# A change to a kernel

A Trainium2 kernel in Tile. Each change is traced through the code before it is run; then its result is given, and at the end why.

## The inputs

From the reference program:

~~~python
D_MODEL = 1024
BATCH = 1
SEQ = 1024
DEPTH = 1
MIX_WIDTH = D_MODEL
HGRN_WIDTH = MIX_WIDTH // 2
HGRN_HEADS = 4
HGRN_HEAD_DIM = HGRN_WIDTH // HGRN_HEADS
CONV_WIDTH = MIX_WIDTH - HGRN_WIDTH
CONV_GROUPS = 8
CONV_K = 3
FFN_CONV_K = 3
D_FF = 2816
CHUNK = 64
EPS = 1e-6
IN_COLS = 4 * HGRN_WIDTH + 3 * CONV_WIDTH
kernel_name = "hgrn2_shortconv_parallel_hybrid"
_drawn_inputs = setup_inputs
def setup_inputs(seed: int = 0) -> dict:
    key = jax.random.key(seed)
    ks = jax.random.split(key, 14)
    f32 = jnp.float32
    def gain(k, shape):
        return 1.0 + 0.05 * jax.random.normal(k, shape, f32)
    return {
        "x": jax.random.normal(ks[0], (BATCH, SEQ, D_MODEL), f32),
        "lb_param": jax.random.normal(ks[1], (DEPTH, HGRN_WIDTH), f32),
        "w_in": jax.random.normal(ks[2], (DEPTH, D_MODEL, IN_COLS), f32) * D_MODEL ** -0.5,
        "w_out": jax.random.normal(ks[3], (DEPTH, MIX_WIDTH, D_MODEL), f32) * MIX_WIDTH ** -0.5,
        "conv_w": jax.random.normal(ks[4], (DEPTH, CONV_K, CONV_WIDTH), f32) * CONV_K ** -0.5,
        "ffn_w_up": jax.random.normal(ks[5], (DEPTH, D_MODEL, 2 * D_FF), f32) * D_MODEL ** -0.5,
        "ffn_conv_w": jax.random.normal(ks[6], (DEPTH, FFN_CONV_K, 2 * D_FF), f32) * FFN_CONV_K ** -0.5,
        "ffn_w_down": jax.random.normal(ks[7], (DEPTH, D_FF, D_MODEL), f32) * D_FF ** -0.5,
        "hgrn_norm_g": gain(ks[8], (DEPTH, HGRN_WIDTH)),
        "pre_mix_g": gain(ks[9], (DEPTH, D_MODEL)),
        "post_mix_g": gain(ks[10], (DEPTH, D_MODEL)),
        "pre_ffn_g": gain(ks[11], (DEPTH, D_MODEL)),
        "post_ffn_g": gain(ks[12], (DEPTH, D_MODEL)),
    }
def setup_inputs(seed=0):
    import zlib
    import numpy as np
    out = dict(_drawn_inputs(seed))
    spreads = {}
    factors = {'hgrn_norm_g': 2.737}
    for name, (base, spread) in spreads.items():
        noise = np.random.default_rng([zlib.crc32(name.encode()), seed]).standard_normal(out[name].shape)
        drawn = base * np.exp(spread * noise) if base else spread * noise
        out[name] = __import__('jax').numpy.asarray(drawn.astype(out[name].dtype))
    for name, factor in factors.items():
        out[name] = (out[name] * factor).astype(out[name].dtype)
    return out
~~~

## The kernel

This version passes the check below. Parts that the changes do not touch are left out, as marked.

~~~python
from collections import deque
from contextlib import ExitStack
import numpy as np
import concourse.bass as bass
import concourse.tile as tile
from concourse import mybir
from concourse._compat import with_exitstack
F32 = mybir.dt.float32
F32R = mybir.dt.float32r
I32 = mybir.dt.int32
U8 = mybir.dt.uint8
AF = mybir.ActivationFunctionType
ALU = mybir.AluOpType
P = 128
D = 1024
T = 1024
TH = 512
NH = 2
KD = D // P
H = 4
C = 128
NC_H = TH // C
FF = 2816
NF = FF // P
NG = NF // 2
KH = KD // 2
EPS = 1e-6
LEVELS = (1, 2, 4, 8, 16, 32, 64)
X = 8 * C
WARM = 9
V_LB, V_HG, V_PRE, V_PREF, V_CONV, V_FCONV = 0, 4, 8, 16, 24, 36
V_N = V_FCONV + 3 * 2 * NF
N_MASK = C + C * len(LEVELS)
@with_exitstack
def decoder_kernel(ctx: ExitStack, tc: tile.TileContext, x, xT, w_sq, w_cv, w_out, w_up, w_dn,
                   vecs, post_g, ident_d, masks_d, out):
    nc = tc.nc
    PSUM = bass.MemoryType.PSUM
    cp = ctx.enter_context(tc.tile_pool(name="const", bufs=1))
    scope1, scope_m, scope_z, scope2 = ExitStack(), ExitStack(), ExitStack(), ExitStack()
    hp = ctx.enter_context(tc.tile_pool(name="halves", bufs=1))
    zp = scope1.enter_context(tc.tile_pool(name="z", bufs=1))
    wp = scope1.enter_context(tc.tile_pool(name="w", bufs=3))
    mp = scope_m.enter_context(tc.tile_pool(name="rows", bufs=1, side="right"))
    zh = scope_z.enter_context(tc.tile_pool(name="z_early", bufs=1, side="right"))
    ap = scope2.enter_context(tc.tile_pool(name="act", bufs=1, side="right"))
    dp = ctx.enter_context(tc.tile_pool(name="scratch", bufs=1, space=bass.MemoryType.DRAM))
    scope_ps = ExitStack()
    ps_mm = scope_ps.enter_context(tc.tile_pool(name="ps_mm", bufs=4, space=PSUM))
    ps_ax = scope_ps.enter_context(tc.tile_pool(name="ps_ax", bufs=4, space=PSUM))
    vec = cp.tile([P, V_N], F32, name="vec")
    ones = cp.tile([P, P], F32, name="ones")
    ident = cp.tile([P, P], F32, name="ident")
    m_diag = zp.tile([P, C], U8, name="m_diag")
    m_lev = zp.tile([P, len(LEVELS), 2, H, 64], U8, name="m_lev")
    conv_halo = zp.tile([P, 4, 2], F32, name="conv_halo")
    warm = cp.tile([P, 1], F32, name="warm")
    nc.scalar.dma_start(vec[:], vecs)
    nc.vector.memset(ones[:], 1.0)
    neg = cp.tile([P, KH], F32, name="neg")
    nc.vector.tensor_scalar(neg[:], vec[:, V_PREF : V_PREF + KH], -1.0, None, ALU.mult)
    nc.scalar.activation(warm[:], ones[:, 0:1], AF.Exp)
    ones_r = zp.tile([P, P], F32R, name="ones_r")
    nc.vector.tensor_copy(ones_r[:], ones[:])
    pw = ps_ax.tile([P, P], F32, tag="ax", name="pw")
    for _ in range(WARM):
        nc.tensor.matmul(pw[:], ones[:], ones[:], start=True, stop=True)
    x1_d = dp.tile([NH, NC_H, P, D], F32, name="x1_d")
    a1_d = dp.tile([P, KD, TH], F32, name="a1_d")
    s_d = dp.tile([P, 7, NG, TH], F32, name="s_d")
    f_d = dp.tile([NF, P, 2, TH], F32, name="f_d")
    def vcol(i):
        return vec[:, i : i + 1]
    def cv(name, dt=F32, shape=(P, TH)):
        return ap.tile(list(shape), dt, tag="cv", bufs=5, name=name)
    def hslot(name):
        return hp.tile([P, TH], F32R, tag="h", bufs=16, name=name)
    def mslot(name):
        return mp.tile([P, D], F32, tag="m", bufs=4, name=name)
    def xslot(name):
        return ap.tile([P, TH], F32, tag="x", bufs=4, name=name)
    smalls = [mp]
    def small(name, n=4):
        return smalls[0].tile([P, n], F32, tag="small", bufs=24, name=name)
    def aux(name, shape=(P, TH)):
        return ps_ax.tile(list(shape), F32, tag="ax", name=name)
    def post_gain(i, pool):
        t = pool.tile([P, D], F32, tag="pg", bufs=1, name=f"pg{i}")
        nc.sync.dma_start(t[:], post_g[i].partition_broadcast(P))
        return t
    def split(src, hi, lo):
        nc.scalar.copy(hi, src)
        nc.vector.tensor_tensor(lo, src, hi.bitcast(F32), ALU.subtract)
    def load_w(src, shape, name, pieces=1, queue=None, gains=None):
        raw = wp.tile(list(shape), F32, tag="wraw", bufs=3, name=f"r_{name}")
        hi = wp.tile(list(shape), F32R, tag="whi", name=f"h_{name}")
        lo = wp.tile(list(shape), F32R, tag="wlo", name=f"l_{name}")
# ... lines 98 to 113 left out
        return hi, lo
    def rstd(ssq, n, name, more=None):
        w = ssq.shape[1]
        t = small(f"rt_{name}", 2 * w)
        r = small(f"rs_{name}", w)
        v, u, y = t[:, :w], t[:, w:], r[:]
        a2 = 8.0 / 3.0
        nc.vector.tensor_scalar(v, ssq, a2**4 / n, a2**4 * EPS, ALU.mult, ALU.add)
        if more is not None:
            nc.vector.scalar_tensor_tensor(v, more, a2**4 / n, v, ALU.mult, ALU.add)
        nc.vector.tensor_scalar(y.bitcast(I32), v.bitcast(I32), -0.5, float(0x5F3759DF), ALU.mult, ALU.add)
        for i in range(2):
            nc.vector.scalar_tensor_tensor(u, y, a2 ** (-2 * i), y, ALU.mult, ALU.mult)
            nc.vector.tensor_tensor(u, u, v, ALU.mult)
            nc.vector.scalar_tensor_tensor(u, u, -10.0 / 3.0, u, ALU.add, ALU.mult)
            nc.vector.scalar_tensor_tensor(y, u, 5.0, y, ALU.add, ALU.mult)
        return r
    fill = deque()
    def tick(n=1):
        for _ in range(n):
            if fill:
                fill.popleft()()
    def mm3_fm(ps, whi, wlo, ahi, alo, first, last, more=False):
        nc.tensor.matmul(ps, whi, ahi, start=first, stop=False, skip_group_check=more)
        nc.tensor.matmul(ps, whi, alo, start=False, stop=False, skip_group_check=more)
        nc.tensor.matmul(ps, wlo, ahi, start=False, stop=last, skip_group_check=more)
    def mm3_tm(ps, ahi, alo, whi, wlo, first, last, more=False):
        nc.tensor.matmul(ps, ahi, whi, start=first, stop=False, skip_group_check=more)
        nc.tensor.matmul(ps, ahi, wlo, start=False, stop=False, skip_group_check=more)
        nc.tensor.matmul(ps, alo, whi, start=False, stop=last, skip_group_check=more)
    def gemm_tile(src, act, name):
        whi, wlo = load_w(src, (P, KD, P), name)
        ps = ps_mm.tile([P, TH], F32, tag="mm", name=f"p_{name}")
        for k in range(KD):
            mm3_fm(ps[:], whi[:, k, :], wlo[:, k, :], act[k][0], act[k][1], k == 0, k == KD - 1)
        return ps
    def gemm_quad(src, act, name, token_major, groups, order=None, pieces=1, rate=1, hooks=None, queue=None,
                  gains=None):
        order = order or list(range(len(act)))
        pss = [ps_mm.tile([P, TH], F32, tag="mm", name=f"p_{name}_{j}") for j in range(4)]
        ws, i0 = {}, 0
        for gi, n in enumerate(groups):
            ks = range(i0, i0 + n)
            for i in ks:
                if i // 2 not in ws:
                    ws[i // 2] = load_w(src[order[i] // 2], (P, 2, TH), f"{name}_{i // 2}", pieces,
                                         queue if i == 0 else None, (gains or {}).get(order[i] // 2))
            for j in range(4):
                for i in ks:
                    whi, wlo = (w[:, i % 2, :] for w in ws[i // 2])
                    js = slice(j * P, (j + 1) * P)
                    ahi, alo = act[order[i]]
                    first, last = i == 0, i == len(act) - 1
                    if token_major:
                        mm3_tm(pss[j][:], ahi[:, js], alo[:, js], whi, wlo, first, last)
                    else:
                        mm3_fm(pss[j][:], whi[:, js], wlo[:, js], ahi, alo, first, last)
                if (i0 + n) % 2 == 0 and j % (4 // rate) == 4 // rate - 1:
                    tick()
            i0 += n
            if hooks and gi in hooks:
                hooks[gi]()
        return pss
    PAIRS = (2, 2, 2, 2)
    def zt(tag, shape, dt=F32, bufs=1, name=None):
        pool = zh if tag in ("S", "F", "UW") else zp
        return pool.tile(list(shape), dt, tag=tag, bufs=bufs, name=name or tag)
    lbt = zp.tile([P, 4, H], F32, name="lbt")
    lbp = vec[:, V_LB : V_LB + H]
    e_, s_, lb, oml = (lbt[:, i, :] for i in range(4))
    nc.vector.tensor_tensor(e_, lbp, lbp, ALU.subtract)
    nc.scalar.activation(e_, e_, AF.Exp)
    nc.vector.reciprocal(s_, e_)
    nc.vector.tensor_tensor(s_, s_, e_, ALU.mult)
    nc.vector.tensor_tensor(lb, s_, s_, ALU.subtract)
    nc.vector.tensor_scalar(oml, lb, -1.0, 1.0, ALU.mult, ALU.add)
    S = zt("S", (P, 2, 8, C))
    nc.gpsimd.memset(S[:], 0.0)
    sums = []
    def make_h(hf):
        act = []
        for k in range(KD):
            xk = xslot(f"xT{hf}_{k}")
            nc.sync.dma_start(xk[:], xT[hf, :, k, :])
            hi, lo = hslot(f"hi{hf}_{k}"), hslot(f"lo{hf}_{k}")
            g = vcol(V_PRE + k)
            nc.scalar.mul(hi[:], xk[:], g)
            nc.vector.scalar_tensor_tensor(lo[:], xk[:], g, hi[:].bitcast(F32), ALU.mult, ALU.subtract)
            act.append((hi[:], lo[:]))
            if hf == 0:
                yield act
                if k == 0:
                    acc = cv("acc")
                    nc.scalar.square(acc[:], xk[:])
                    sums.append(acc)
                else:
                    sq = cv(f"sq_{k}")
                    nc.scalar.square(sq[:], xk[:])
                    nc.vector.tensor_tensor(sums[0][:], sums[0][:], sq[:], ALU.add)
        yield act
    def stats_by_feature():
        pc = aux("pc", (P, NC_H))
        for c in range(NC_H):
            nc.tensor.matmul(pc[:, c : c + 1], sums[0][:, c * C : (c + 1) * C], ones[:, 0:1], start=True, stop=True)
        return rstd(pc[:], D, "x0")
    def stats(hf):
        ssq = small(f"ssx{hf}")
        for c in range(NC_H):
            xc = mslot(f"xs{hf}_{c}")
            nc.sync.dma_start(xc[:], x[hf, c])
            nc.scalar.activation(xc[:], xc[:], AF.Square, accum_out=ssq[:, c : c + 1])
        return rstd(ssq[:], D, f"x{hf}")
    def by_token(hf, r):
        pb = aux(f"pb{hf}", (P, NC_H, C))
        dg = cv(f"dg{hf}", shape=(P, NC_H, C))
        for c in range(NC_H):
            nc.vector.tensor_scalar(dg[:, c, :], ident[:], r[:, c : c + 1], None, ALU.mult)
            nc.tensor.matmul(pb[:, c, :], ones[:], dg[:, c, :], start=True, stop=True)
        rb = zt("rb", (P, TH), name=f"rb{hf}")
        nc.scalar.copy(rb[:], pb.rearrange("p c t -> p (c t)"))
        return rb
    def by_token_through_dram(hf, r):
        rd = dp.tile([NC_H, C], F32, name=f"rd{hf}")
        nc.sync.dma_start(rd.rearrange("c p -> p c"), r[:])
        rb = zt("rb", (P, TH), name=f"rb{hf}")
        nc.sync.dma_start(rb[:], rd.rearrange("c p -> (c p)").partition_broadcast(P))
        return rb
    def for_values(hf, r):
        rq = small(f"rq{hf}")
        nc.gpsimd.tensor_scalar(rq[:], r[:], float(P) ** -0.5, None, ALU.mult)
        return rq
    def evac_f(hf, pss, rb):
        F = zt("F", (P, 2, 8, C), name=f"F{hf}")
        UW = zt("UW", (P, 4, 8, C), name=f"UW{hf}")
        Fv = F.rearrange("p x (g j) t -> p x g j t", j=H)
        kv = UW.rearrange("p (x s) (g j) t -> p x s g j t", x=2, j=H)[:, :, 0]
        for j, ps in enumerate(pss):
            t = cv(f"tf{hf}_{j}")
            nc.vector.tensor_tensor(t[:], ps[:], rb[:], ALU.mult)
            tv = t.rearrange("p (g x t) -> p x g t", g=2, x=2)
            fj, kj = Fv[:, :, :, j, :], kv[:, :, :, j, :]
            nc.scalar.activation(fj, tv, AF.Sigmoid)
            nc.scalar.activation(kj, tv, AF.Sigmoid, scale=-1.0)
            nc.vector.tensor_scalar(fj, fj, oml[:, j : j + 1], lb[:, j : j + 1], ALU.mult, ALU.add)
            nc.vector.tensor_scalar(kj, kj, oml[:, j : j + 1], None, ALU.mult)
        return F, UW
    def evac_q(hf, pss, rb, UW):
        nc.scalar.activation(warm[:], ones[:, 0:1], AF.Silu)
        qv = UW.rearrange("p (x s) (g j) t -> p x s g j t", x=2, j=H)[:, :, 1]
        for j, ps in enumerate(pss):
            t = cv(f"tq{hf}_{j}")
            nc.vector.tensor_tensor(t[:], ps[:], rb[:], ALU.mult)
            nc.scalar.activation(qv[:, :, :, j, :], t.rearrange("p (g x t) -> p x g t", g=2, x=2), AF.Silu)
    def evac_v(hf, pss, rq):
        v = []
        for c, ps in enumerate(pss):
            t = zt("v", (P, TH), bufs=4, name=f"v{hf}_{c}")
            nc.scalar.mul(t[:], ps[:], rq[:, c : c + 1])
            v.append(t)
        return v
    def evac_g(hf, pss, r):
        gg = []
        for c, ps in enumerate(pss):
            t = zt("gg", (P, TH), bufs=4, name=f"gg{hf}_{c}")
            nc.scalar.activation(t[:], ps[:], AF.Silu, scale=r[:, c : c + 1])
            gg.append(t)
        return gg
    def score_steps(hf, F, UW):
        kq = {}
        def products(xi, g):
            gs = slice(g * H, (g + 1) * H)
            p = cv(f"kq{hf}_{xi}_{g}", shape=(P, H, C))
            nc.vector.tensor_tensor(p[:], UW[:, 2 * xi, gs, :], UW[:, 2 * xi + 1, gs, :], ALU.mult)
            hi = cv(f"kqh{hf}_{xi}_{g}", F32R, (P, H, C))
            lo = cv(f"kql{hf}_{xi}_{g}", F32R, (P, H, C))
            split(p[:], hi[:], lo[:])
            kq[xi, g] = hi, lo
        def diag(xi, g):
            gs = slice(g * H, (g + 1) * H)
            hi, lo = kq[xi, g]
            ps = aux(f"sd{hf}_{xi}_{g}", (P, H, C))
            nc.tensor.matmul(ps[:], ones_r[:], hi[:], start=True, stop=False)
            nc.tensor.matmul(ps[:], ones_r[:], lo[:], start=False, stop=True)
            nc.vector.copy_predicated(S[:, xi, gs, :], m_diag[:].unsqueeze(1).to_broadcast([P, H, C]), ps[:])
            if xi == 1:
                q = UW.rearrange("p (x s) g t -> p x s g t", x=2)[:, :, 1, gs, :]
                nc.vector.tensor_tensor(q, q, F[:, :, gs, :], ALU.mult)
        def view(t, width, offset, *dims):
            return bass.AP(tensor=t[:].tensor, offset=offset, ap=[[width, P], *[list(d) for d in dims]])
        lhss = {}
        def prepare(li, g):
            h = LEVELS[li]
            lhs = zt("lhs", (P, H, C), bufs=2, name=f"lhs{hf}_{li}_{g}")
            nc.scalar.copy(lhs.rearrange("p i (b two h) -> p (i b) two h", two=2, h=h),
                           view(UW, 4 * X, g * H * C, (2 * h, H * C // (2 * h)), (3 * X + h, 2), (1, h)))
            lhss[li, g] = lhs
# ... lines 310 to 329 left out
        def chain(*fs):
            def run():
                for f, *args in fs:
                    f(*args)
            return run
# ... lines 335 to 344 left out
    def chunk_steps(hf, F, UW, v, gg, ma):
        ma_hi, ma_lo = ma
        def make(c):
# ... lines 348 to 351 left out
            K, Q = UW[:, 2 * xi], UW[:, 2 * xi + 1]
            hs = [(j, g * H + j, slice(j * C, (j + 1) * C)) for j in range(H)]
            box = {}
            def scores():
                ps = aux(f"so{n}", (P, H, C))
                for j, ph, _ in hs:
                    nc.tensor.transpose(ps[:, j, :], S[:, 1, ph, :], ident[:])
                nc.scalar.copy(S[:, 1, g * H : (g + 1) * H, :], ps[:])
# ... lines 360 to 396 left out
            def finish():
                cs = slice(c * C, (c + 1) * C)
                pt = aux(f"mt{n}", (P, H, C))
                for j, _, js in hs:
                    nc.tensor.transpose(pt[:, j, :], box["mx"][:, js], ident[:])
                nc.scalar.copy(ma_hi[:, :, cs], pt[:])
                nc.vector.tensor_tensor(ma_lo[:, :, cs], pt[:], ma_hi[:, :, cs].bitcast(F32), ALU.subtract)
# ... lines 404 to 406 left out
    def z_conv(hf, act, rb, rates, at_end):
# ... lines 408 to 441 left out
        return res
    def normed(pss, nh, gain, ssq, ms, name):
        for c in range(NC_H):
            if nh == 0:
                ms.append(mslot(f"m_{name}_{c}"))
            ns = slice(nh * TH, (nh + 1) * TH)
            junk = cv(f"jk_{name}_{nh}_{c}")
            nc.scalar.activation(junk[:], pss[c][:], AF.Square, accum_out=ssq[:, 4 * nh + c : 4 * nh + c + 1])
            nc.vector.tensor_tensor(ms[c][:, ns], pss[c][:], gain[:, ns], ALU.mult)
    def out_proj(hf, mix, gain, hooks=None):
        ssq = small(f"ssm{hf}", 8)
        s1 = small(f"s1{hf}", 8)
        ms, rs, xs = [], {}, {}
        def scale():
            with tc.high_priority():
                rs[0] = rstd(ssq[:, 0:4], D, f"m{hf}", ssq[:, 4:8])
        def rows(c):
            xs[c] = []
            for nh in range(2):
                n = f"xr{hf}_{c}_{nh}"
                xs[c].append(xslot(n) if hf == 0 else zt(("v", "gg")[nh], (P, TH), bufs=4, name=n))
                nc.sync.dma_start(xs[c][nh][:], x[hf, c][:, nh * TH : (nh + 1) * TH])
        def residual(c):
            m = ms[c]
            if c not in xs:
                rows(c)
            for nh in range(2):
                ns = slice(nh * TH, (nh + 1) * TH)
                nc.vector.scalar_tensor_tensor(m[:, ns], m[:, ns], rs[0][:, c : c + 1], xs[c][nh][:], ALU.mult, ALU.add)
            nc.sync.dma_start(x1_d[hf, c], m[:])
            for i in range(2):
                junk = cv(f"j1{hf}_{c}_{i}")
                nc.scalar.activation(junk[:], m[:, i * TH : (i + 1) * TH], AF.Square,
                                     accum_out=s1[:, 4 * i + c : 4 * i + c + 1])
        def scale2():
            with tc.high_priority():
                rs[1] = rstd(s1[:, 0:4], D, f"n{hf}", s1[:, 4:8])
        def normalize(c):
            nc.vector.tensor_scalar(ms[c][:], ms[c][:], rs[1][:, c : c + 1], None, ALU.mult)
        for nh in range(2):
            if nh and hf:
                for c in range(NC_H):
                    rows(c)
            pss = gemm_quad(w_out[nh], mix, f"wo{hf}_{nh}", True, (2, 2, 4) if nh and hf else PAIRS, order=[4, 5, 6, 7, 0, 1, 2, 3],
                            gains={i: [vcol(V_HG + 2 * i), vcol(V_HG + 2 * i + 1)] for i in range(2)},
                            hooks=hooks if nh == 0 else None)
            normed(pss, nh, gain, ssq, ms, f"o{hf}")
        fill.extend([scale, *(lambda c=c: residual(c) for c in range(NC_H)), scale2,
                     *(lambda c=c: normalize(c) for c in range(NC_H))])
        return ms
    def transposed(ps, ms, k):
        for c in range(NC_H):
            nc.tensor.transpose(ps[:, c * C : (c + 1) * C], ms[c][:, k * P : (k + 1) * P], ident[:])
        return ps
    def make_a1(ms, act):
        for k in range(KD):
            pv = transposed(aux(f"ht_{k}")[:], ms, k)
            hi, lo = hslot(f"uhi_{k}"), hslot(f"ulo_{k}")
            g = vcol(V_PREF + k)
            raw = cv(f"a1_{k}")
            nc.scalar.mul(hi[:], pv, g)
            nc.scalar.mul(raw[:], pv, g)
            nc.vector.tensor_tensor(lo[:], raw[:], hi[:].bitcast(F32), ALU.subtract)
            nc.sync.dma_start(a1_d[:, k, :], raw[:])
            act.append((hi[:], lo[:]))
    hgen = make_h(0)
    act_a = next(hgen)
    class Lazy:
        def __len__(self):
            return KD
        def __getitem__(self, k):
            while len(act_a) <= k:
                next(hgen)
            return act_a[k]
    first = {}
    def scale_a():
        for _ in hgen:
            pass
        nc.sync.dma_start(ident[:], ident_d)
        with tc.high_priority():
            first["r"] = stats_by_feature()
    def scale_a_rows():
        with tc.high_priority():
            first["rows"] = by_token(0, first["r"])
    pss = gemm_quad(w_sq[0], Lazy(), "f0", False, (1, 1, 1, 1, 1, 1, 1, 1), pieces=2, queue=nc.scalar,
                    hooks={6: scale_a, 7: scale_a_rows})
    r0 = first["r"]
    rb0 = first["rows"]
    rq0 = for_values(0, r0)
    F0, UW0 = evac_f(0, pss, rb0)
    pss = gemm_quad(w_sq[1], act_a, "q0", False, PAIRS)
    evac_q(0, pss, rb0, UW0)
    for i in range(2):
        mf = xslot(f"mf{i}")
        nc.sync.dma_start(mf[:], masks_d[:, i * TH : (i + 1) * TH])
        mv = mf.rearrange("p (l x n) -> p l x n", x=2, n=64)
        if i == 0:
            nc.gpsimd.tensor_copy(m_diag[:], mf[:, 0:C])
        for l in range(1 - i, 4):
            nc.gpsimd.tensor_copy(m_lev[:, 4 * i + l - 1], mv[:, l].unsqueeze(2).to_broadcast([P, 2, H, 64]))
    def mixers(hf, act, F, UW, rb, rq, r, ma, conv_rates, at_end=None):
        fill.extend(score_steps(hf, F, UW))
        v = evac_v(hf, gemm_quad(w_sq[2], act, f"i{hf}", True, PAIRS, rate=2), rq)
        gg = evac_g(hf, gemm_quad(w_sq[3], act, f"g{hf}", True, PAIRS, rate=2), r)
        fill.extend(chunk_steps(hf, F, UW, v, gg, ma))
        mb = z_conv(hf, act, rb, conv_rates, at_end)
        return [(ma[0][:, j, :], ma[1][:, j, :]) for j in range(H)] + mb
    def ma_tiles(hf):
        return [zt(t, (P, H, TH), F32R, name=f"{t}{hf}") for t in ("mah", "mal")]
    act_b = []
    r1 = stats(1)
    mix_a = mixers(0, act_a, F0, UW0, rb0, rq0, r0, ma_tiles(0), (1, 1, 1, 1, 1, 1, 1, 1, 1, 1, 2, 2),
                   at_end=lambda: act_b.extend(list(make_h(1))[-1]))
    rb1 = by_token_through_dram(1, r1)
    rq1 = for_values(1, r1)
    pss = gemm_quad(w_sq[0], act_b, "f1", False, PAIRS)
    tick(len(fill))
    nc.gpsimd.memset(S[:, 1], 0.0)
    F1, UW1 = evac_f(1, pss, rb1)
    gain = post_gain(0, ap)
    x1a = out_proj(0, mix_a, gain)
    evac_q(1, gemm_quad(w_sq[1], act_b, "q1", False, PAIRS, rate=2), rb1, UW1)
    mix_b = mixers(1, act_b, F1, UW1, rb1, rq1, r1, ma_tiles(1), (1, 1, 1, 1, 1, 1, 1, 1, 2, 2, 2, 2))
    a1 = []
    x1b = out_proj(1, mix_b, gain, hooks={0: lambda: make_a1(x1a, a1), 1: lambda: tick(len(fill))})
    a_hi, a_lo = {}, {}
    def take(op, hi, lo):
        a_hi[op], a_lo[op] = hi, lo
    take(1, [a1[k][0] for k in range(KH)], [a1[k][1] for k in range(KH)])
    take(2, [a1[k + KH][0] for k in range(KH)], [a1[k + KH][1] for k in range(KH)])
    def product(ps, w, i, op, first=False):
        hi, lo = w
        for k in range(KH):
            mm3_fm(ps, hi[:, i, k], lo[:, i, k], a_hi[op][k], a_lo[op][k], first and k == 0, k == KH - 1, not first)
    order = [j + s * NG for j in range(NG) for s in range(2)]
    box = [{} for _ in order]
    AHEAD = 8
    ah_w = zh.tile([P, 2, 2, KH, P], F32, tag="F", name="ah_w")
    ah_x = zh.tile([P, 2, 2, 2, KH, P], F32R, tag="UW", name="ah_x")
    ah_f = zh.tile([P, 2, 2, TH], F32, tag="S", name="ah_f")
    def ahead(ns, keep):
        for i, n in enumerate(ns):
            nc.sync.dma_start(ah_w[:, i], w_up[order[n]][:, 0:2])
            split(ah_w[:, i], ah_x[:, i, 0], ah_x[:, i, 1])
        banks = [aux(f"pA{n}") for n in ns]
        to = [keep.get(n, ah_f[:, i]) for i, n in enumerate(ns)]
        for p, op in ((1, 1), (0, 2)):
            for i, n in enumerate(ns):
                product(banks[i][:], (ah_x[:, i, 0], ah_x[:, i, 1]), p, op, p == 1)
                nc.scalar.copy(to[i][:, p], banks[i][:])
                if p == 0 and n not in keep:
                    nc.sync.dma_start(f_d[n], to[i])
    for n in range(1, AHEAD - 1, 2):
        ahead((n, n + 1), {})
    tick(len(fill))
    scope1.close()
    scope_l, scope_a, scope_b = ExitStack(), ExitStack(), ExitStack()
    fp = scope_l.enter_context(tc.tile_pool(name="ffn", bufs=1, reuse_waits="tile"))
    pa, pb = [None], [None]
    def ft(tag, shape, name, bufs=1, dt=F32, pool=None):
        return (pool or fp).tile(list(shape), dt, tag=tag, bufs=bufs, name=name)
    def parts(src, tags, shape, name, bufs=1, pool=None):
        hi = ft(tags[0], shape, f"h{name}", bufs, F32R, pool)
        lo = ft(tags[1], shape, f"l{name}", bufs, F32R, pool)
        split(src, hi[:], lo[:])
        return hi, lo
    def load_up(n):
        w = ft("W", (P, 4, KH, P), f"w{n}", pool=pb[0] if n % 2 else fp)
        nc.sync.dma_start(w[:], w_up[order[n]])
        return w
    def two_banks(pool, name):
        return pool.tile([P, 2, TH], F32, tag="two", name=name)
    def marked(ps):
        nc.tensor.matmul(ps, a_hi[1][0][:, :P], a_hi[1][0], start=True, stop=True)
    def snap(ps, name):
        t = ft("s", (P, TH), name, 4, pool=pa[0])
        nc.scalar.copy(t[:], ps)
        return t
    def head_weights(n):
        b = box[n]
        w = b["w"] = load_up(n)
        b["x"] = parts(w[:, 0:2], ("xh", "xl"), (P, 2, KH, P), f"_x{n}", 2, pb[0])
    def head_1(n):
        b = box[n]
        g = b["g"] = two_banks(ps_g, f"pG{n}")
        product(g[:, 1], b["x"], 1, 1, True)
        nc.scalar.copy(g[:, 0], g[:, 1])
    def head_2(n):
        b = box[n]
        product(b["g"][:, 0], b.pop("x"), 0, 2)
    def take_back(n):
        t = box[n].pop("f", None)
        if t is None:
            t = ft("f", (P, 2, TH), f"f{n}", 2, pool=pb[0])
            nc.sync.dma_start(t[:], f_d[n])
        g = box[n]["g"] = two_banks(ps_g, f"pG{n}")
        if n < 2:
            marked(g[:, 0])
            marked(g[:, 1])
        nc.scalar.copy(g[:], t[:])
    def mid_weights(n):
        b = box[n]
        w = b["w"] = b.get("w") or load_up(n)
        t = ft("T", (P, 3, KH, P), f"t{n}")
        nc.vector.tensor_tensor(t[:, 1:3], w[:, 2:4], w[:, 1:3], ALU.subtract)
        nc.vector.tensor_tensor(t[:, 0], w[:, 3], t[:, 1], ALU.subtract)
        nc.vector.tensor_tensor(w[:, 2], w[:, 0], t[:, 0], ALU.subtract)
        b["t"] = parts(t[:], ("th", "tl"), (P, 3, KH, P), f"_t{n}")
    def mid(n):
        b = box[n]
        a = b["g"][:, 1]
        v = b["v"] = two_banks(ps_v, f"pV{n}")
        if n == 0:
            product(v[:, 1], b["t"], 1, 5, True)
        product(a, b["t"], 0, 6)
        s2 = snap(a, f"s2_{n}")
        if n:
            product(v[:, 1], b["t"], 1, 5, True)
        if n < 2:
            marked(v[:, 0])
        nc.vector.tensor_tensor(v[:, 0], v[:, 1], s2[:], ALU.add)
        product(a, b["t"], 2, 7)
        s3 = snap(a, f"s3_{n}")
        nc.vector.tensor_tensor(v[:, 1], v[:, 1], s3[:], ALU.add)
    def tail_weights(n):
        b = box[n]
        b["y"] = parts(b.pop("w")[:, 2:4], ("bh", "bl"), (P, 2, KH, P), f"_b{n}")
    def conv(ps, a, i):
        c = ps.rearrange("p x t -> p (x t)")
        wc = [vcol(V_FCONV + 3 * i + t) for t in range(3)]
        nc.scalar.mul(a[:], c, wc[2])
        nc.vector.scalar_tensor_tensor(a[:, 1:], c[:, : T - 1], wc[1], a[:, 1:], ALU.mult, ALU.add)
        nc.vector.scalar_tensor_tensor(a[:, 2:], c[:, : T - 2], wc[0], a[:, 2:], ALU.mult, ALU.add)
    def tail_1(n):
        b = box[n]
        product(b["g"][:, 1], b["y"], 0, 4)
        g = b["o"] = ft("ag", (P, T), f"g{n}", 3, pool=pa[0])
        conv(b.pop("g"), g, order[n])
        nc.scalar.activation(g[:], g[:], AF.Silu)
    def tail_2(n):
        b = box[n]
        product(b["v"][:, 0], b.pop("y"), 1, 3)
        v = ft("av", (P, T), f"v{n}", 2, pool=pa[0])
        conv(b.pop("v"), v, NF + order[n])
        g = b["o"]
        nc.vector.tensor_tensor(g[:], g[:], v[:], ALU.mult)
        if n % 2:
            down_operands(n // 2, box[n - 1].pop("o"), b.pop("o"))
    def down_operands(j, g0, g1):
        a11, a21, a12, a22 = g0[:, :TH], g0[:, TH:], g1[:, :TH], g1[:, TH:]
        s = ft("S", (P, 3, TH), f"S{j}", pool=pa[0])
        nc.vector.tensor_tensor(s[:, 0], a21, a22, ALU.add)
        nc.vector.tensor_tensor(a21, a11, a21, ALU.subtract)
        nc.vector.tensor_tensor(s[:, 1], s[:, 0], a11, ALU.subtract)
        nc.vector.tensor_tensor(s[:, 2], a12, s[:, 1], ALU.subtract)
        nc.sync.dma_start(s_d[:, 2:4, j], g1.rearrange("p (x t) -> p x t", x=2))
        nc.sync.dma_start(s_d[:, 0:2, j], g0.rearrange("p (x t) -> p x t", x=2))
        nc.sync.dma_start(s_d[:, 4:7, j], s[:])
    box[0]["f"] = ft("f", (P, 2, TH), "f0")
    mid_weights(0)
    ahead((AHEAD - 1, 0), {0: box[0]["f"]})
    comb = (P, KH, TH)
    hi2, lo2, hi1, lo1, hi7, lo7, hi4, lo4, hi3, lo3 = (
        ft(f"c{i}", comb, f"c{i}", dt=F32R) for i in ("2h", "2l", "1h", "1l", "7h", "7l", "4h", "4l", "3h", "3l"))
    raws = []
    for k in range(KH):
        if k < 2:
            t = ft(("bh", "bl")[k], (P, 2, TH), f"a1r{k}")
            nc.sync.dma_start(t[:], a1_d[:, k::KH])
            raws.append((t[:, 0], t[:, 1]))
        else:
            ts = xslot(f"a1r{k}"), xslot(f"a1r{k + KH}")
            for i in range(2):
                nc.sync.dma_start(ts[i][:], a1_d[:, k + i * KH])
            raws.append((ts[0][:], ts[1][:]))
    for k in range(KH):
        a11, a12 = raws[k]
        q1, q2 = cv(f"q1_{k}"), cv(f"q2_{k}")
        pt = [ps_mm.tile([P, TH], F32, tag="mm", name=f"ht{k + i * KH}") for i in range(2)]
# ... lines 721 to 723 left out
        nc.scalar.mul(q1[:], p21, g21)
        nc.vector.scalar_tensor_tensor(q1[:], p22, g22, q1[:], ALU.mult, ALU.add)
        nc.vector.tensor_tensor(q2[:], q1[:], a11, ALU.subtract)
        nc.scalar.mul(hi4[:, k], p22, g22)
        nc.vector.scalar_tensor_tensor(a11, p21, neg[:, k : k + 1], a11, ALU.mult, ALU.add)
        nc.vector.scalar_tensor_tensor(lo4[:, k], p22, g22, hi4[:, k].bitcast(F32), ALU.mult, ALU.subtract)
        nc.vector.tensor_tensor(a12, a12, q2[:], ALU.subtract)
        split(q2[:], hi2[:, k], lo2[:, k])
        split(q1[:], hi1[:, k], lo1[:, k])
    for op, hi, lo in ((4, hi4, lo4), (5, hi1, lo1), (6, hi2, lo2), (7, hi7, lo7), (3, hi3, lo3)):
        take(op, [hi[:, k] for k in range(KH)], [lo[:, k] for k in range(KH)])
    for k in range(KH):
        split(raws[k][0], hi7[:, k], lo7[:, k])
    for k in range(KH):
        split(raws[k][1], hi3[:, k], lo3[:, k])
    scope2.close()
# ... lines 740 to 742 left out
    pa[0] = scope_a.enter_context(tc.tile_pool(name="ffn_a", bufs=1, side="right", reuse_waits="tile"))
    pb[0] = scope_b.enter_context(tc.tile_pool(name="ffn_b", bufs=1, side="right", reuse_waits="tile"))
    ps_v = ctx.enter_context(tc.tile_pool(name="ps_v", bufs=2, space=PSUM, reuse_waits="tile"))
    ps_g = ctx.enter_context(tc.tile_pool(name="ps_g", bufs=2, space=PSUM, reuse_waits="tile"))
    for n in range(NF + 1):
        last = n == NF
        if n >= AHEAD and not last:
            head_weights(n)
            head_1(n)
        elif n < AHEAD:
            take_back(n)
        if n and not last:
            mid_weights(n)
        if n:
            tail_1(n - 1)
        if n >= AHEAD and not last:
            head_2(n)
        if n:
            tail_2(n - 1)
        if not last:
            mid(n)
            tail_weights(n)
    GR = [(0, 2), (2, 2), (4, 2), (6, 1), (7, 2), (9, 2)]
    S_AT = {1: 0, 7: 1, 2: 2, 4: 3, 5: 4, 6: 5, 3: 6}
    EARLY = 2
    early = []
    with tc.high_priority():
        s = ft("W", (P, 4, TH), "s_early")
        nc.sync.dma_start(s[:], s_d[:, 0, 0:4])
        for gi in range(EARLY):
            w = ft("f", (P, 2, TH), f"b11_early{gi}", 2, pool=pb[0])
            nc.sync.dma_start(w[:], w_dn[0, 0, :, 2 * gi : 2 * gi + 2])
            early.append([])
            for k in range(2):
                t = [hslot(f"{p}_early{gi}_{k}") for p in ("hs", "ls", "hw", "lw")]
                split(s[:, 2 * gi + k], t[0][:], t[1][:])
                split(w[:, k], t[2][:], t[3][:])
                early[gi].append(tuple(p[:] for p in t))
    scope_l.close()
    scope_b.close()
    fp = ctx.enter_context(tc.tile_pool(name="down", bufs=1, reuse_waits="tile"))
    ts = {}
    def raw_w(kh, nh, i, n, name):
        t = ft("wr", (P, 2, TH), name, 5)
        nc.sync.dma_start(t[:, :n], w_dn[kh, nh, :, i : i + n])
        return t
    def t_slot(i, gi, n):
        return ft(f"T{i}_{n}", (P, n, TH), f"T{i}_{gi}", len(GR) - 1 if n == 2 else 1)
    def t_1(gi, n, b11, b12):
        t = ts[1, gi] = t_slot(1, gi, n)
        nc.vector.tensor_tensor(t[:], b12[:, :n], b11[:, :n], ALU.subtract)
    def right_operand(op, gi, i, n):
        nm = f"{op}_{gi}"
        if op == 1:
            b = raw_w(0, 0, i, n, f"b11_{nm}")
            t_1(gi, n, b, raw_w(0, 1, i, n, f"b12_{nm}"))
            return b
        if op == 2:
            b = raw_w(1, 0, i, n, f"b21_{nm}")
            b12 = raw_w(0, 1, i, n, f"b12_{nm}")
            if gi < EARLY:
                t_1(gi, n, raw_w(0, 0, i, n, f"b11_{nm}"), b12)
            b22 = raw_w(1, 1, i, n, f"b22_{nm}")
            t2 = ts[2, gi] = t_slot(2, gi, n)
            t3 = ts[3, gi] = t_slot(3, gi, n)
            nc.vector.tensor_tensor(t2[:], b22[:, :n], ts[1, gi][:], ALU.subtract)
            nc.vector.tensor_tensor(t3[:], b22[:, :n], b12[:, :n], ALU.subtract)
            return b
        if op == 3:
            return raw_w(1, 1, i, n, f"b22_{nm}")
        if op == 4:
            b = raw_w(1, 0, i, n, f"b21_{nm}")
            nc.vector.tensor_tensor(b[:, :n], b[:, :n], ts[2, gi][:, :n], ALU.subtract)
            return b
        return ts[{5: 1, 6: 2, 7: 3}[op], gi]
    def down_granule(op, gi):
        i, n = GR[gi]
        s = ft("sr", (P, 2, TH), f"s{op}_{gi}", 4)
        nc.sync.dma_start(s[:, :n], s_d[:, S_AT[op], i : i + n])
        w = right_operand(op, gi, i, n)
        res = []
        for src, nm in ((s, "s"), (w, "w")):
            hi = ft("hl", (P, 2, TH), f"h{nm}{op}_{gi}", 12, F32R)
            lo = ft("hl", (P, 2, TH), f"l{nm}{op}_{gi}", 12, F32R)
            split(src[:, :n], hi[:, :n], lo[:, :n])
            res.append((hi, lo))
        return [tuple(t[:, k] for pr in res for t in pr) for k in range(n)]
    def down_product(op, pss, first=False, joined=0, made=()):
        runs = [[gi] for gi in range(len(GR) - joined)] + ([list(range(len(GR) - joined, len(GR)))] if joined else [])
        for gis in runs:
            ks = [(gi, k, t) for gi in gis
                  for k, t in enumerate(made[gi] if gi < len(made) else down_granule(op, gi))]
            for cs in ((0, 1), (2, 3)):
                for gi, k, (shi, slo, whi, wlo) in ks:
                    for c in cs:
                        js = slice(c * P, (c + 1) * P)
                        f, l = gi == 0 and k == 0, gi == len(GR) - 1 and k == GR[gi][1] - 1
                        mm3_tm(pss[c], shi[:, js], slo[:, js], whi, wlo, first and f, l, not first)
    def four_banks(name):
        v, g = two_banks(ps_v, f"{name}v"), two_banks(ps_g, f"{name}g")
        return [v[:, 0], v[:, 1], g[:, 0], g[:, 1]]
    def row(name):
        return hp.tile([P, TH], F32, tag="h", bufs=16, name=name)
    def keep(pss, name):
        res = []
        for c in range(NC_H):
            t = row(f"{name}{c}")
            nc.scalar.copy(t[:], pss[c])
            res.append(t)
        return res
    def result(hf, nh, c, ps, more=None):
        ns = slice(nh * TH, (nh + 1) * TH)
        m = ms[hf][c][:, ns]
        sq = ssq[hf][:, 4 * nh + c : 4 * nh + c + 1]
        junk = ft("jk", (P, TH), f"jy{hf}{nh}{c}", pool=dr)
        if more is None:
            nc.scalar.activation(junk[:], ps, AF.Square, accum_out=sq)
            nc.vector.tensor_tensor(m, ps, gain[:, ns], ALU.mult)
        else:
            nc.vector.tensor_tensor(m, ps, more[:], ALU.add)
            nc.scalar.activation(junk[:], m, AF.Square, accum_out=sq)
            nc.vector.tensor_tensor(m, m, gain[:, ns], ALU.mult)
    def finish_rows(hf, cs):
        c0, c1 = cs[0], cs[-1] + 1
        r = rstd(ssq[hf][:, c0:c1], D, f"y{hf}{c0}", ssq[hf][:, 4 + c0 : 4 + c1])
        for c in cs:
            for nh in range(2):
                xk = row(f"xr{hf}{c}{nh}")
                ns = slice(nh * TH, (nh + 1) * TH)
                nc.sync.dma_start(xk[:], x1_d[hf, c][:, ns])
                m = ms[hf][c][:, ns]
                nc.vector.scalar_tensor_tensor(m, m, r[:, c - c0 : c - c0 + 1], xk[:], ALU.mult, ALU.add)
                nc.sync.dma_start(out[hf, c][:, ns], m)
    bx, by = four_banks("pX"), four_banks("pY")
    down_product(1, bx, True, made=early)
    scope_a.close()
    dr = ctx.enter_context(tc.tile_pool(name="down_rows", bufs=1, side="right", reuse_waits="tile"))
    smalls[0] = dr
    gain = post_gain(1, fp)
    ms = [[ft("my", (P, D), f"my{hf}_{c}", 8, pool=dr) for c in range(NC_H)] for hf in range(NH)]
    ssq = [small(f"ssy{hf}", 8) for hf in range(NH)]
    s1 = keep(bx, "ds1_")
    down_product(2, by, True)
    down_product(6, bx)
    for c in range(NC_H):
        result(0, 0, c, by[c], s1[c])
    s2 = keep(bx, "ds2_")
    down_product(7, bx)
    s3 = keep(bx, "ds3_")
    down_product(5, by, True)
    for c in range(NC_H):
        result(1, 1, c, by[c], s3[c])
    down_product(3, by)
    for c in range(NC_H):
        result(0, 1, c, by[c], s2[c])
    down_product(4, bx, joined=3)
    finish_rows(0, range(NC_H))
    for cs in ((0, 1), (2, 3)):
        for c in cs:
            result(1, 0, c, bx[c])
        finish_rows(1, cs)
def _masks():
    m = np.zeros((P, N_MASK), np.float32)
    m[:, :C] = np.eye(C, dtype=np.float32)
    p = np.arange(C)[:, None]
    t = np.arange(C)
    for li, h in enumerate(LEVELS):
        same = p // (2 * h) == t // (2 * h)
        left_p, left_t = (p // h) % 2 == 0, (t // h) % 2 == 0
        o = C + C * li
        m[:, o : o + 64] = (same & left_p)[:, ~left_t]
        m[:, o + 64 : o + C] = (same & ~left_p)[:, left_t]
    return m
def _tiles(w):
    return np.ascontiguousarray(w.reshape(-1, P, w.shape[1] // P, P).transpose(2, 1, 0, 3))
def _quads(w):
    return np.ascontiguousarray(w.reshape(-1, 2, P, w.shape[1] // TH, TH).transpose(3, 0, 2, 1, 4))
def kernel(**inputs):
    import concourse.bacc as _bacc
    from concourse.bass_utils import run_bass_kernel_spmd as _run
    a = {k: np.asarray(v) for k, v in inputs.items()}
    x = np.ascontiguousarray(a["x"][0].reshape(NH, NC_H, C, D))
    xT = np.ascontiguousarray(a["x"][0].reshape(NH, TH, KD, P).transpose(0, 3, 2, 1))
    w_in = _quads(a["w_in"][0])
    w_sq = np.ascontiguousarray(w_in[[1, 0, 2, 3]])
    b_, c_, h_ = (_tiles(a["w_in"][0][:, TH * i : TH * (i + 1)]) for i in (4, 5, 6))
    w_cv = np.ascontiguousarray(np.stack([c_, h_, b_], axis=1).reshape(12, P, KD, P))
    w_up = _tiles(a["ffn_w_up"][0]).reshape(2, NF, P, 2, KH, P)
    w_up = np.ascontiguousarray(np.stack([w_up[0, :, :, 1], w_up[0, :, :, 0], w_up[1, :, :, 0], w_up[1, :, :, 1]], 2))
    w_dn = np.ascontiguousarray(a["ffn_w_down"][0].reshape(2, NG, P, 2, TH).transpose(0, 3, 2, 1, 4))
    def cols(v, n):
        return v.reshape(n, P).T
    def conv_cols(w, n):
        return w.reshape(3, n, P).transpose(2, 1, 0).reshape(P, 3 * n)
# ... lines 937 to 946 left out
    args = [nc.dram_tensor(n, v.shape, mybir.dt.from_np(v.dtype), kind="ExternalInput").ap()
            for n, v in arrays.items()]
    args.append(nc.dram_tensor("out", (NH, NC_H, C, D), F32, kind="ExternalOutput").ap())
# ... lines 950 to 954 left out
~~~

## The check

Each version is built for the chip and then run in the instruction-level simulator with its race detector on. The run must end, and the outputs must be finite and agree with the reference within bounds. A version can fail by a data race, a semaphore race, a deadlock, NaN or inf, wrong values, a read of memory that it has not written, or a refusal by the build. The simulator fills memory that was never written with NaN and refuses most reads of bytes that still belong to an earlier tile. Tile gives a tile its slot at its first write; tiles of one tag take their slots in the order in which the code first writes them, while other ready work may be reordered; a deadlock over slots is found when the kernel is built.

## Change 1, to the kernel above

~~~diff
--- before.py
+++ after.py
@@ -58,7 +58,6 @@
     nc.scalar.dma_start(vec[:], vecs)
     nc.vector.memset(ones[:], 1.0)
     neg = cp.tile([P, KH], F32, name="neg")
-    nc.vector.tensor_scalar(neg[:], vec[:, V_PREF : V_PREF + KH], -1.0, None, ALU.mult)
     nc.scalar.activation(warm[:], ones[:, 0:1], AF.Exp)
     ones_r = zp.tile([P, P], F32R, name="ones_r")
     nc.vector.tensor_copy(ones_r[:], ones[:])
@@ -148,9 +147,10 @@
             mm3_fm(ps[:], whi[:, k, :], wlo[:, k, :], act[k][0], act[k][1], k == 0, k == KD - 1)
         return ps
     def gemm_quad(src, act, name, token_major, groups, order=None, pieces=1, rate=1, hooks=None, queue=None,
-                  gains=None):
+                  gains=None, banks=None):
         order = order or list(range(len(act)))
-        pss = [ps_mm.tile([P, TH], F32, tag="mm", name=f"p_{name}_{j}") for j in range(4)]
+        pss = [banks(f"p_{name}_{j}") if banks else ps_mm.tile([P, TH], F32, tag="mm", name=f"p_{name}_{j}")
+               for j in range(4)]
         ws, i0 = {}, 0
         for gi, n in enumerate(groups):
             ks = range(i0, i0 + n)
@@ -178,15 +178,6 @@
     def zt(tag, shape, dt=F32, bufs=1, name=None):
         pool = zh if tag in ("S", "F", "UW") else zp
         return pool.tile(list(shape), dt, tag=tag, bufs=bufs, name=name or tag)
-    lbt = zp.tile([P, 4, H], F32, name="lbt")
-    lbp = vec[:, V_LB : V_LB + H]
-    e_, s_, lb, oml = (lbt[:, i, :] for i in range(4))
-    nc.vector.tensor_tensor(e_, lbp, lbp, ALU.subtract)
-    nc.scalar.activation(e_, e_, AF.Exp)
-    nc.vector.reciprocal(s_, e_)
-    nc.vector.tensor_tensor(s_, s_, e_, ALU.mult)
-    nc.vector.tensor_tensor(lb, s_, s_, ALU.subtract)
-    nc.vector.tensor_scalar(oml, lb, -1.0, 1.0, ALU.mult, ALU.add)
     S = zt("S", (P, 2, 8, C))
     nc.gpsimd.memset(S[:], 0.0)
     sums = []
@@ -513,6 +504,15 @@
             while len(act_a) <= k:
                 next(hgen)
             return act_a[k]
+    lbt = zp.tile([P, 4, H], F32, name="lbt")
+    lbp = vec[:, V_LB : V_LB + H]
+    e_, s_, lb, oml = (lbt[:, i, :] for i in range(4))
+    nc.vector.tensor_tensor(e_, lbp, lbp, ALU.subtract)
+    nc.scalar.activation(e_, e_, AF.Exp)
+    nc.vector.reciprocal(s_, e_)
+    nc.vector.tensor_tensor(s_, s_, e_, ALU.mult)
+    nc.vector.tensor_tensor(lb, s_, s_, ALU.subtract)
+    nc.vector.tensor_scalar(oml, lb, -1.0, 1.0, ALU.mult, ALU.add)
     first = {}
     def scale_a():
         for _ in hgen:
@@ -523,14 +523,14 @@
     def scale_a_rows():
         with tc.high_priority():
             first["rows"] = by_token(0, first["r"])
+        first["FU"] = evac_f(0, pss, first["rows"])
     pss = gemm_quad(w_sq[0], Lazy(), "f0", False, (1, 1, 1, 1, 1, 1, 1, 1), pieces=2, queue=nc.scalar,
-                    hooks={6: scale_a, 7: scale_a_rows})
+                    hooks={6: scale_a})
     r0 = first["r"]
-    rb0 = first["rows"]
+    qss = gemm_quad(w_sq[1], act_a, "q0", False, PAIRS, hooks={0: scale_a_rows}, banks=aux)
+    rb0, (F0, UW0) = first["rows"], first["FU"]
     rq0 = for_values(0, r0)
-    F0, UW0 = evac_f(0, pss, rb0)
-    pss = gemm_quad(w_sq[1], act_a, "q0", False, PAIRS)
-    evac_q(0, pss, rb0, UW0)
+    evac_q(0, qss, rb0, UW0)
     for i in range(2):
         mf = xslot(f"mf{i}")
         nc.sync.dma_start(mf[:], masks_d[:, i * TH : (i + 1) * TH])
@@ -576,6 +576,7 @@
     order = [j + s * NG for j in range(NG) for s in range(2)]
     box = [{} for _ in order]
     AHEAD = 8
+    nc.vector.tensor_scalar(neg[:], vec[:, V_PREF : V_PREF + KH], -1.0, None, ALU.mult)
     ah_w = zh.tile([P, 2, 2, KH, P], F32, tag="F", name="ah_w")
     ah_x = zh.tile([P, 2, 2, 2, KH, P], F32R, tag="UW", name="ah_x")
     ah_f = zh.tile([P, 2, 2, TH], F32, tag="S", name="ah_f")
@@ -672,15 +673,17 @@
         nc.scalar.mul(a[:], c, wc[2])
         nc.vector.scalar_tensor_tensor(a[:, 1:], c[:, : T - 1], wc[1], a[:, 1:], ALU.mult, ALU.add)
         nc.vector.scalar_tensor_tensor(a[:, 2:], c[:, : T - 2], wc[0], a[:, 2:], ALU.mult, ALU.add)
-    def tail_1(n):
+    def product_4(n):
+        product(box[n]["g"][:, 1], box[n]["y"], 0, 4)
+    def product_3(n):
+        product(box[n]["v"][:, 0], box[n]["y"], 1, 3)
+    def gate(n):
         b = box[n]
-        product(b["g"][:, 1], b["y"], 0, 4)
         g = b["o"] = ft("ag", (P, T), f"g{n}", 3, pool=pa[0])
         conv(b.pop("g"), g, order[n])
         nc.scalar.activation(g[:], g[:], AF.Silu)
-    def tail_2(n):
+    def value(n):
         b = box[n]
-        product(b["v"][:, 0], b.pop("y"), 1, 3)
         v = ft("av", (P, T), f"v{n}", 2, pool=pa[0])
         conv(b.pop("v"), v, NF + order[n])
         g = b["o"]
@@ -753,12 +756,18 @@
             take_back(n)
         if n and not last:
             mid_weights(n)
-        if n:
-            tail_1(n - 1)
-        if n >= AHEAD and not last:
-            head_2(n)
-        if n:
-            tail_2(n - 1)
+        if n and n < AHEAD:
+            product_3(n - 1)
+            product_4(n - 1)
+            gate(n - 1)
+            value(n - 1)
+        elif n:
+            product_4(n - 1)
+            gate(n - 1)
+            if not last:
+                head_2(n)
+            product_3(n - 1)
+            value(n - 1)
         if not last:
             mid(n)
             tail_weights(n)
@@ -783,7 +792,7 @@
     fp = ctx.enter_context(tc.tile_pool(name="down", bufs=1, reuse_waits="tile"))
     ts = {}
     def raw_w(kh, nh, i, n, name):
-        t = ft("wr", (P, 2, TH), name, 5)
+        t = ft("wr", (P, 2, TH), name, 8)
         nc.sync.dma_start(t[:, :n], w_dn[kh, nh, :, i : i + n])
         return t
     def t_slot(i, gi, n):
@@ -791,22 +800,27 @@
     def t_1(gi, n, b11, b12):
         t = ts[1, gi] = t_slot(1, gi, n)
         nc.vector.tensor_tensor(t[:], b12[:, :n], b11[:, :n], ALU.subtract)
+    def early_t1(gi):
+        i, n = GR[gi]
+        t_1(gi, n, raw_w(0, 0, i, n, f"b11_t{gi}"), raw_w(0, 1, i, n, f"b12_t{gi}"))
     def right_operand(op, gi, i, n):
         nm = f"{op}_{gi}"
         if op == 1:
+            if gi < 2 * EARLY:
+                early_t1(gi - EARLY)
             b = raw_w(0, 0, i, n, f"b11_{nm}")
             t_1(gi, n, b, raw_w(0, 1, i, n, f"b12_{nm}"))
             return b
         if op == 2:
             b = raw_w(1, 0, i, n, f"b21_{nm}")
-            b12 = raw_w(0, 1, i, n, f"b12_{nm}")
-            if gi < EARLY:
-                t_1(gi, n, raw_w(0, 0, i, n, f"b11_{nm}"), b12)
             b22 = raw_w(1, 1, i, n, f"b22_{nm}")
             t2 = ts[2, gi] = t_slot(2, gi, n)
-            t3 = ts[3, gi] = t_slot(3, gi, n)
             nc.vector.tensor_tensor(t2[:], b22[:, :n], ts[1, gi][:], ALU.subtract)
-            nc.vector.tensor_tensor(t3[:], b22[:, :n], b12[:, :n], ALU.subtract)
+            return b
+        if op == 7:
+            b12 = raw_w(0, 1, i, n, f"b12_{nm}")
+            b = raw_w(1, 1, i, n, f"b22_{nm}")
+            nc.vector.tensor_tensor(b[:, :n], b[:, :n], b12[:, :n], ALU.subtract)
             return b
         if op == 3:
             return raw_w(1, 1, i, n, f"b22_{nm}")
@@ -814,10 +828,10 @@
             b = raw_w(1, 0, i, n, f"b21_{nm}")
             nc.vector.tensor_tensor(b[:, :n], b[:, :n], ts[2, gi][:, :n], ALU.subtract)
             return b
-        return ts[{5: 1, 6: 2, 7: 3}[op], gi]
+        return ts[{5: 1, 6: 2}[op], gi]
     def down_granule(op, gi):
         i, n = GR[gi]
-        s = ft("sr", (P, 2, TH), f"s{op}_{gi}", 4)
+        s = ft("sr", (P, 2, TH), f"s{op}_{gi}", 6)
         nc.sync.dma_start(s[:, :n], s_d[:, S_AT[op], i : i + n])
         w = right_operand(op, gi, i, n)
         res = []
@@ -832,7 +846,7 @@
         for gis in runs:
             ks = [(gi, k, t) for gi in gis
                   for k, t in enumerate(made[gi] if gi < len(made) else down_granule(op, gi))]
-            for cs in ((0, 1), (2, 3)):
+            for cs in ((0,), (1,), (2,), (3,)) if len(gis) > 1 else ((0, 1), (2, 3)):
                 for gi, k, (shi, slo, whi, wlo) in ks:
                     for c in cs:
                         js = slice(c * P, (c + 1) * P)
@@ -864,7 +878,7 @@
             nc.vector.tensor_tensor(m, m, gain[:, ns], ALU.mult)
     def finish_rows(hf, cs):
         c0, c1 = cs[0], cs[-1] + 1
-        r = rstd(ssq[hf][:, c0:c1], D, f"y{hf}{c0}", ssq[hf][:, 4 + c0 : 4 + c1])
+        r = rstd(ssq[hf][:, 4 + c0 : 4 + c1], D, f"y{hf}{c0}", ssq[hf][:, c0:c1])
         for c in cs:
             for nh in range(2):
                 xk = row(f"xr{hf}{c}{nh}")
@@ -897,10 +911,9 @@
         result(0, 1, c, by[c], s2[c])
     down_product(4, bx, joined=3)
     finish_rows(0, range(NC_H))
-    for cs in ((0, 1), (2, 3)):
-        for c in cs:
-            result(1, 0, c, bx[c])
-        finish_rows(1, cs)
+    for c in range(NC_H):
+        result(1, 0, c, bx[c])
+        finish_rows(1, [c])
 def _masks():
     m = np.zeros((P, N_MASK), np.float32)
     m[:, :C] = np.eye(C, dtype=np.float32)
~~~

### Trace

1. Hunks in order.
 - `neg` multiply removed from the head; re-added after `AHEAD = 8`.
 - `gemm_quad` gains `banks`; PSUM tiles may come from `aux`, pool `ps_ax`, tag "ax", 4 bufs.
 - The `lbt` block moves below `Lazy`.
 - `scale_a_rows` also runs `evac_f`; it moves from hook 7 of f0 to hook 0 of q0, and q0 takes `banks=aux`.
 - `tail_1`/`tail_2` become `product_4`, `gate`, `product_3`, `value`, reordered for n < 8.
 - "wr" 5 to 8 slots, "sr" 4 to 6; `early_t1` added; T3 dropped, op 7 computes its operand itself.
 - Joined run walks one bank at a time.
 - `finish_rows` swaps the two sums; the last rows are finished one c at a time.

2. `neg`. Its first read is `neg[:, k : k + 1]` in the combination loop, after the second `ahead` use and well after the moved write. `vec` was loaded at the head and `cp` stays open. VectorE from SBUF to SBUF. Closed.

3. `lbt`. The readers `oml` and `lb` are in `evac_f`, called only from the q0 hook, later than the moved block. The names are plain locals of the kernel function, bound before any call. Closed.

4. Names in `scale_a_rows`: `evac_f(0, pss, ...)` reads the enclosing `pss`. When the hook runs, `pss` is the f0 result, since q0 is assigned to `qss`. `first["r"]` was set by hook 6 of f0. `act_a` has 8 entries, because `scale_a` drains `hgen`. Values are right if the schedule exists.

5. Is there PSUM for it? `ps_mm` has 4 banks and `ps_ax` has 4, together all 8 banks. The four f0 tiles fill `ps_mm` until `evac_f` reads them. Tag "ax" is then counted in order of first write:
 - `pw`, slot 0: warm-up matmuls, no further reader, soon released.
 - `pc`, slot 1: written in `stats_by_feature`, released after `rstd` reads it.
 - `p_q0_0`, `p_q0_1`, `p_q0_2`, `p_q0_3`: four live tiles.
 - `pb0`: `aux(f"pb{hf}", (P, NC_H, C))` in `by_token`.
 The shape of `pb0` is 4 x 128 fp32 = 2048 bytes, one full bank.

6. Where does the code write `pb0`? In `gemm_quad`, group 0 has n = 2, so `for j in range(4)` runs all four j with i = 0 and 1 before `hooks[gi]()`. With i = 0, `start` is true on `pss[0]` to `pss[3]`, so all four are first written before the hook. `pb0` is the fifth tile of a tag with four slots.

7. Can one of the q0 tiles be released first? Each still receives matmuls for i = 2 to 7. Its only reader is in `evac_q`: `nc.vector.tensor_tensor(t[:], ps[:], rb[:], ALU.mult)`. That `rb` is `rb0`, written by `nc.scalar.copy(rb[:], pb.rearrange(...))`. So the release of any q0 bank needs `rb0`, `rb0` needs `pb0`, and `pb0` needs a released q0 bank. The loop is closed within the code; no other tile of the tag holds a slot that could be given up, since `pw` and `pc` already made room for q0.

8. Does `tc.high_priority()` around `by_token` save it? It could move ready work earlier. But tiles of one tag are first written in code order, and in code order `pb0` follows `p_q0_3`. Priority does not let `pb0` take the slot ahead of it. Could f0's banks help? They belong to `ps_mm`, and their release needs `evac_f`, which also needs `rb0`. In the version before, `by_token` ran while "ax" held nothing live but `pc`, and q0 used `ps_mm` after `evac_f`; that is the difference.

9. FFN loop. n = 1: `product_3(0)`, `product_4(0)`, `gate`, `value`. `v[:, 0]` was completed by `mid(0)`; `product_3` adds into it and `value` reads after; `g[:, 1]` likewise before `gate` pops it. "y" is no longer popped, but its slot is governed by recorded accesses. n = 8 keeps product 4, head 2, product 3; n = 22 skips `head_2`. Closed.

10. Down stage. `early_t1` runs at gi = 2 and 3 for groups 0 and 1, both n = 2. T1_2 has 5 slots for groups 0, 1, 2, 4, 5; group 3 has T1_1. `ts[1, gi]` exists for all before op 2. Op 7 forms B22 - B12, as T3 did. Space per partition: "wr" +12288 bytes, "sr" +8192, T3 removed -(5 x 4096 + 2048) = -22528; net -2048. Closed.

11. Joined run: 3 granules x 4 = 12 "hl" tiles, 12 slots. The banks are still each written in granule order. `finish_rows(1, [c])` gives w = 1: columns 4 + c and c, both written by earlier `result` calls; the sum is the same in either order. Closed.

12. Weighing: the late stages hold. The fault met first is structural: four q0 tiles own all of tag "ax" when `pb0` asks for a fifth slot, and their readers wait for data derived from `pb0`. It depends on no timing, so the build's slot allocation is expected to find the cycle and report a deadlock. Left-out lines such as those of `load_w` and `score_steps` do not enter it.

Verdict before the run: it deadlocks (chance of passing: 4 in 100).

### Result

The version deadlocked.

~~~text
DeadlockException: Deadlock detected!
Tile pr0_1_1208 (needed by I-1209, InstMemset from kernel.py::412) is waiting for a slot of tag 'pr' of pool 'z' (bufs=1); all of that tag's slots are held by pr0_0_1077.
Tile hi1_0_1614 (needed by I-1616, InstActivation from kernel.py::191) is waiting for a slot of tag 'h' of pool 'halves' (bufs=16); all of that tag's slots are held by hi0_0_115, hi0_1_155, hi0_2_185, hi0_3_206, hi0_4_236, hi0_5_257, hi0_6_287, hi0_7_308, lo0_0_116, lo0_1_156, lo0_2_186, lo0_3_207, lo0_4_237, lo0_5_258, lo0_6_288, lo0_7_309.
Tile pb0_379 (needed by I-382, InstMatmult from kernel.py::222) is waiting for a slot of tag 'ax' of pool 'ps_ax' (bufs=4); all of that tag's slots are held by p_q0_0_345, p_q0_1_346, p_q0_2_347, p_q0_3_348.
Tile xT1_4_1636 (needed by I-1637, InstDMACopy from kernel.py::188) is waiting for a slot of tag 'x' of pool 'act' (bufs=4); all of that tag's slots are held by xT1_0_1612, xT1_1_1618, xT1_2_1624, xT1_3_1630.
Tile p_i0_0_561 (needed by I-571, InstMatmult from kernel.py::140) is waiting for a slot of tag 'mm' of pool 'ps_mm' (bufs=4); all of that tag's slots are held by p_f0_0_126, p_f0_1_127, p_f0_2_128, p_f0_3_129.
Tile h_i0_3_713 (needed by I-716, InstTensorCopy from kernel.py::91) is waiting for a slot of tag 'whi' of pool 'w' (bufs=3); all of that tag's slots are held by h_i0_0_566, h_i0_1_612, h_i0_2_665.
Tile r_g0_2_880 (needed by I-883, InstDMACopy from kernel.py::107) is waiting for a slot of tag 'wraw' of pool 'w' (bufs=3); all of that tag's slots are held by r_g0_0_776, r_g0_1_828, r_i0_3_712.
If the tiles on a line above must be live at the same time, raise bufs= for their tag or give some of them another tag.
  line 963, in kernel: with tile.TileContext(nc) as tc:
~~~

## Trying a fix

Steps 6 to 8 found it: pb0_379 (I-382) lacks an "ax" slot, all four held by p_q0_0_345 to p_q0_3_348. The repair writes `pb0` before q0's banks by returning `scale_a_rows` to f0's hook 7. `evac_f` and `banks=aux` stay, so q0 still starts before f0's evacuation.

~~~diff
--- before.py
+++ after.py
@@ -524,9 +524,10 @@
         with tc.high_priority():
             first["rows"] = by_token(0, first["r"])
+    def evac_a():
         first["FU"] = evac_f(0, pss, first["rows"])
     pss = gemm_quad(w_sq[0], Lazy(), "f0", False, (1, 1, 1, 1, 1, 1, 1, 1), pieces=2, queue=nc.scalar,
-                    hooks={6: scale_a})
+                    hooks={6: scale_a, 7: scale_a_rows})
     r0 = first["r"]
-    qss = gemm_quad(w_sq[1], act_a, "q0", False, PAIRS, hooks={0: scale_a_rows}, banks=aux)
+    qss = gemm_quad(w_sq[1], act_a, "q0", False, PAIRS, hooks={0: evac_a}, banks=aux)
     rb0, (F0, UW0) = first["rows"], first["FU"]
     rq0 = for_values(0, r0)
~~~

In code order "ax" now holds `pw`, `pc`, `pb0`, then four q0 tiles. The first three are released after last uses that need no q0 bank, so all four slots come free. `evac_f` then releases "mm", and `evac_q` releases "ax". No tile, slot or byte is added. The remaining risk is a second fault in the FFN or down stage, which the build never reached; their slot counts and space close on recount. Chance of passing: 88 in 100.

The patched version passed the check.

The run confirms that the build finds a schedule and that the later stages pass, with no chip run of the patched version. It cures the fault: `pb0` is first written before any q0 bank. Given up is q0's first group standing ahead of `by_token` in code order; that group still precedes `evac_f`, and q0's later groups follow it. Another repair would form `rb0` with `by_token_through_dram`, used for the second half, which takes no PSUM tile.

## Why change 1 failed

The rule comes from the stated check: tiles of one tag are first written in code order, so a tile cannot take a slot ahead of earlier ones whose release depends on it. `tc.high_priority()` does not change that order. Before the change, `by_token` took its bank while no q0 tile existed, and q0 used "mm", with its tiles behind `evac_f` in code order.

On a chip. The build stops while the instructions are being ordered, so no program exists and nothing reaches a chip.

The trace in hindsight. The forecast was right. Steps 5 to 7 decided it, and the message confirms step 8's doubt about priority and f0's banks. The byte sum of step 10 recounts: 12288 + 8192 - 22528 = -2048. Step 3 is false where it says that `evac_f` is called only from the q0 hook: `F1, UW1 = evac_f(1, pss, rb1)` calls it directly for the second half. That call is also later than the moved `lbt` block, so the step's conclusion stands. The sums that step 11 calls the same in either order are equal only up to rounding. The deciding steps 5 to 7 do not rest on left-out lines. The message does not touch the code checked in steps 9 to 11; the patched version keeps that code and passes.

To carry over. When tiles move to a tag that others share, or the order of first writes within a tag changes, take each tile of the tag in that order. If the earlier tiles can still fill all its slots, at least one of them must be able to finish its last use without anything that depends on the new tile. Here a hook inside q0 wrote the fifth tile, and the last uses of all four earlier ones needed what it produced.
